# A change to a kernel

A Trainium2 kernel in Tile. Each change is traced through the code before it is run; then its result is given, and at the end why.

## The inputs

From the reference program:

~~~python
D_MODEL = 2048
BATCH = 1
SEQ = 256
DEPTH = 2
CHUNK = 64
Q_BLOCK = 128
D_MIX = D_MODEL
D_POOL = D_MIX // 2
D_DIFF = D_MIX - D_POOL
POOL_WINDOWS = (2, 4, 8, 16)
N_POOL_GROUPS = len(POOL_WINDOWS)
POOL_GROUP_DIM = D_POOL // N_POOL_GROUPS
DIFF_HEADS = 8
DIFF_V_DIM = D_DIFF // DIFF_HEADS
DIFF_QK_DIM = DIFF_V_DIM // 2
D_QK = DIFF_HEADS * 2 * DIFF_QK_DIM
D_IN = 2 * D_POOL + 2 * D_QK + 2 * D_DIFF
ROPE_THETA = 10000.0
EPS = 1e-6
NEG_INF = -1e30
kernel_name = "hybrid_pool_diffattn_sandwich_adaln"
_drawn_inputs = setup_inputs
def setup_inputs(seed: int = 0) -> dict:
    key = jax.random.key(seed)
    ks = jax.random.split(key, 20)
    f32 = jnp.float32
    nrm = lambda k, shape, s: jax.random.normal(k, shape, f32) * s
    x = jax.random.normal(ks[0], (BATCH, SEQ, D_MODEL), f32)
    c = jax.random.normal(ks[1], (BATCH, D_MODEL), f32)
    offset = jax.random.randint(ks[2], (BATCH, 1), 0, 8192, dtype=jnp.int32)
    positions = offset + jnp.arange(SEQ, dtype=jnp.int32)[None, :]
    return {
        "x": x,
        "c": c,
        "positions": positions,
        "w_ada": nrm(ks[3], (DEPTH, D_MODEL, 3 * D_MODEL), 0.1 * D_MODEL ** -0.5),
        "b_ada": nrm(ks[4], (DEPTH, 3 * D_MODEL), 0.01),
        "g_pre": 1.0 + nrm(ks[5], (DEPTH, D_MODEL), 0.02),
        "w_in": nrm(ks[6], (DEPTH, D_MODEL, D_IN), D_MODEL ** -0.5),
        "w_pool": nrm(ks[7], (DEPTH, N_POOL_GROUPS, POOL_GROUP_DIM, POOL_GROUP_DIM), POOL_GROUP_DIM ** -0.5),
        "pool_scale": 1.0 + nrm(ks[8], (DEPTH, D_POOL), 0.02),
        "lambda_q1": nrm(ks[9], (DEPTH, DIFF_QK_DIM), 0.1),
        "lambda_k1": nrm(ks[10], (DEPTH, DIFF_QK_DIM), 0.1),
        "lambda_q2": nrm(ks[11], (DEPTH, DIFF_QK_DIM), 0.1),
        "lambda_k2": nrm(ks[12], (DEPTH, DIFF_QK_DIM), 0.1),
        "subln_g": 1.0 + nrm(ks[13], (DEPTH, DIFF_V_DIM), 0.02),
        "w_out": nrm(ks[14], (DEPTH, D_MIX, D_MODEL), D_MIX ** -0.5),
        "g_post": 1.0 + nrm(ks[15], (DEPTH, D_MODEL), 0.02),
    }
def setup_inputs(seed=0):
    import zlib
    import numpy as np
    out = dict(_drawn_inputs(seed))
    spreads = {}
    factors = {'pool_scale': 3.661, 'lambda_q1': 3.883, 'subln_g': 3.893, 'g_post': 2.684}
    for name, (base, spread) in spreads.items():
        noise = np.random.default_rng([zlib.crc32(name.encode()), seed]).standard_normal(out[name].shape)
        drawn = base * np.exp(spread * noise) if base else spread * noise
        out[name] = __import__('jax').numpy.asarray(drawn.astype(out[name].dtype))
    for name, factor in factors.items():
        out[name] = (out[name] * factor).astype(out[name].dtype)
    return out
~~~

## The kernel

This version passes the check below.

~~~python
import math
from contextlib import ExitStack
import numpy as np
import concourse.bass as bass
import concourse.tile as tile
from concourse import mybir
from concourse._compat import with_exitstack
F32 = mybir.dt.float32
F32R = mybir.dt.float32r
BF16 = mybir.dt.bfloat16
I32 = mybir.dt.int32
AF = mybir.ActivationFunctionType
ALU = mybir.AluOpType
AX = mybir.AxisListType
PSUM = bass.MemoryType.PSUM
DEPTH = 2
S = 256
D = 2048
P = 128
NST = S // P
KT = D // P
NB = 512
H = 8
DQK = 64
HALF = 32
CHUNK = 64
WINDOWS = (2, 4, 8, 16)
EPS = 1e-6
NEG = -1e30
SCALE = 1.0 / math.sqrt(DQK)
LAM_INIT = [0.8 - 0.6 * math.exp(-0.3 * i) for i in range(DEPTH)]
INV_FREQ = (
    1.0, 0.7498942, 0.56234133, 0.4216965, 0.31622776, 0.23713736, 0.17782794, 0.13335215,
    0.1, 0.074989416, 0.05623413, 0.04216965, 0.03162278, 0.023713736, 0.017782794, 0.013335215,
    0.01, 0.0074989423, 0.0056234132, 0.004216965, 0.0031622779, 0.0023713738, 0.0017782794, 0.0013335214,
    0.001, 0.0007498942, 0.0005623413, 0.0004216965, 0.0003162278, 0.00023713738, 0.00017782794, 0.00013335215,
)
U, GP, Q, K, V, GD = (0, 1), (2, 3), (4, 5), (6, 7), (8, 9), (10, 11)
def _pi_parts():
    hi, lo = 2 * math.pi, 2.4492935982947064e-16
    parts, rem = [], hi
    for _ in range(5):
        q = 2.0 ** (math.floor(math.log2(rem)) - 7)
        p = math.floor(rem / q) * q
        parts.append(p)
        rem -= p
    last = parts[:2] + [(hi - parts[0] - parts[1]) + lo]
    return parts, last
class Unit:
    def __init__(self, w, l, nb, k, first, last, more):
        self.w, self.l, self.nb, self.k = w, l, nb, k
        self.first, self.last, self.more = first, last, more
        self.extras = []
        self.group, self.far, self.quiet = 0, False, False
class Watched:
    def __init__(self, clock, key, eng):
        self.clock, self.key, self.eng = clock, key, eng
    def __getattr__(self, name):
        f = getattr(self.eng, name)
        def call(*args, **kw):
            aps = [x for x in args if hasattr(x, "tensor")]
            named = {k: x for k, x in kw.items() if hasattr(x, "tensor")}
            outs = [named.pop(k) for k in ("out", "accum_out") if k in named]
            if "out" not in kw:
                outs.insert(0, aps.pop(0))
            table = [n for f, n in Clock.TABLES for x in args if type(x) is type(f) and x == f]
            self.clock.note(self.key, name, outs, aps + list(named.values()), "accum_out" in kw, table)
            return f(*args, **kw)
        return call
class Clock:
    ENGINES = ("tensor", "vector", "scalar", "gpsimd", "sync")
    COST = {"vector": (0.07, 1.05e-3, 0.01, 0.13), "scalar": (0.085, 0.86e-3, 0.13, 0.15), "gpsimd": (0.25, 2.3e-3, 0.0, 0.15)}
    TABLES = ((AF.Exp, 1), (AF.Silu, 2), (AF.Sin, 3))
    MB_US, LANDING = 0.40, 1.6
    COLD = (2.0, 3.4)
    RINGS = {"raw": 4, "ada": 3, "whi": 3, "wlo": 3, "acc": 4}
    def __init__(self, nc):
        self.now = dict.fromkeys(self.ENGINES, 0.0)
        self.wrote, self.used, self.last = {}, {}, 0.0
        self.link, self.table, self.rings, self.cold = 0.0, 0, {}, 0.0
        for k in self.ENGINES:
            setattr(self, k, Watched(self, k, getattr(nc, k)))
    @staticmethod
    def region(x):
        step = x.ap[0][0]
        p, f = divmod(x.offset, step) if step else (0, x.offset)
        n = x.tensor.name
        if n.startswith(("acc", "ps")):
            return n, 0, P, 0, 1
        return n, p, p + x.ap[0][1], f, f + 1 + sum(abs(s) * (c - 1) for s, c in x.ap[1:])
    @staticmethod
    def latest(d, x):
        n, p0, p1, f0, f1 = Clock.region(x)
        return max((e[4] for e in d.get(n, ()) if e[0] < p1 and p0 < e[1] and e[2] < f1 and f0 < e[3]), default=0.0)
    @staticmethod
    def mark(d, x, t):
        n, p0, p1, f0, f1 = Clock.region(x)
        d[n] = [e for e in d.get(n, ()) if not (p0 <= e[0] and e[1] <= p1 and f0 <= e[2] and e[3] <= f1 and e[4] <= t)]
        d[n].append((p0, p1, f0, f1, t))
    def tile(self, tag, name):
        if tag in self.RINGS:
            r = self.rings.setdefault(tag, [])
            if len(r) >= self.RINGS[tag]:
                old = r[-self.RINGS[tag]]
                t = max(e[4] for d in (self.used, self.wrote) for e in d.get(old, [(0,) * 5]))
                self.used[name] = [(0, P, 0, 1 << 20, t)]
            r.append(name)
    def note(self, key, op, outs, ins, total, table):
        size = lambda x: math.prod(x.shape[1:])
        outs, ins = ([x for x in xs if not x.tensor.name.startswith(("in_", "out_"))] for xs in (outs, ins))
        t = was = self.now[key]
        for x in ins:
            t = max(t, self.latest(self.wrote, x))
            if key != "tensor" and x.tensor.name.startswith(("acc", "ps")):
                t = max(t, self.latest(self.used, x))
        for x in outs:
            if key != "tensor" or not self.wrote.get(x.tensor.name):
                t = max(t, self.latest(self.used, x))
        if "dma" in op:
            self.now[key] = t + 0.35
            x = (outs + ins)[0]
            self.link = max(self.link, t + 0.8) + size(x) * x.shape[0] * 4e-6 / self.MB_US
            end, done = t, self.link + self.LANDING
        elif key == "tensor":
            n, dt, began = size(outs[0]), ins[-1].dtype, t
            if op == "transpose":
                t += 0.109
            elif dt == F32:
                t += max(0.109, 0.835e-3 * n) * (1 if ins[0].shape[0] == DQK else 2)
            else:
                t += 0.0135 + 0.4167e-3 * n if dt == F32R else 0.08
            if began - was > self.COLD[0]:
                self.cold = began + self.COLD[1]
            t = max(t, min(self.cold, 2 * t - began))
            end, done = t, t + 0.27
            self.now[key] = t
        else:
            fixed, each, accum, after = self.COST[key]
            if table and table[0] != self.table:
                self.table = table[0]
                t += 1.29
            t += fixed + each * max(size(x) for x in outs + ins) + total * accum
            end, done = t, t + after
            self.now[key] = t
        for x in ins:
            self.mark(self.used, x, end)
        for x in outs:
            self.mark(self.wrote, x, done)
            self.mark(self.used, x, done)
        self.last = max(self.last, done)
class Kern:
    def __init__(self, ctx, tc, a, out):
        self.tc, self.nc, self.a, self.out = tc, Clock(tc.nc), a, out
        pool = lambda name, bufs, **kw: ctx.enter_context(tc.tile_pool(name=name, bufs=bufs, **kw))
        self.cp = pool("cp", 1)
        self.sp = pool("sp", 2)
        self.zp = pool("zp", 12)
        self.hp = pool("hp", 9)
        self.rawp = pool("rawp", 4)
        self.wp = pool("wp", 3)
        self.adap = pool("adap", 3)
        self.tp = pool("tp", 4)
        self.pp = pool("pp", 2)
        self.accp = pool("accp", 4, space=PSUM)
        self.psp = pool("psp", 4, space=PSUM)
        self.dp = pool("dp", 2, space=bass.MemoryType.DRAM)
        self.names = 0
        self.live = 0
    def name(self, s):
        self.names += 1
        return f"{s}{self.names}"
    def t(self, pool, shape, tag, dt=F32, **kw):
        tile = pool.tile(shape, dt, tag=tag, name=self.name(tag), **kw)
        self.nc.tile(tag, tile.tensor.name)
        return tile
    def ps(self):
        self.live += 1
        return self.t(self.psp, [P, 512], "ps")
    def setup(self):
        nc, a, cp = self.nc, self.a, self.cp
        self.cb = self.t(cp, [P, D], "cb")
        nc.sync.dma_start(self.cb[0:1, :], a["c"])
        consts = self.t(cp, [P, HALF + P], "consts")
        nc.scalar.dma_start(consts, a["consts"])
        self.invf, self.ident = consts[:, :HALF], consts[:, HALF:]
        self.pos_i = self.t(cp, [P, NST], "posi", I32)
        nc.sync.dma_start(self.pos_i, a["positions"])
        self.cols = self.t(cp, [P, DEPTH, 89], "cols")
        nc.scalar.dma_start(self.cols, a["cols"])
        self.ones = self.t(cp, [1, P], "ones")
        nc.vector.memset(self.ones, 1.0)
        self.halfpi = self.t(cp, [P, 1], "halfpi")
        nc.vector.memset(self.halfpi, math.pi / 2)
        self.ind = self.t(cp, [P, P], "ind", BF16)
        nc.vector.memset(self.ind, 0.0)
        self.neg = self.t(cp, [P, 2, CHUNK], "neg", BF16)
        nc.vector.memset(self.neg, NEG)
        for m in range(2):
            nc.vector.memset(self.ind[m * DQK : m * DQK + 1, 0:CHUNK], 1.0)
        self.sqj = self.t(cp, [P, NB], "sqj", BF16)
        self.load_x()
        for j in range(4):
            b, c = self.ps(), self.cb[:, j * 512 : (j + 1) * 512]
            nc.tensor.matmul(b, self.ones, c[0:1, :], start=True, stop=True)
            nc.scalar.copy(c, b)
            if j == 2:
                self.xss = self.t(self.sp, [P, NST, 4], "xss")
                self.square(0, 0)
        self.live -= 4
        self.rope_angles()
        for i in range(1, 4):
            self.square(0, i, nc.vector)
        self.b1 = self.t(cp, [P, DEPTH, 32], "b1")
        nc.vector.tensor_scalar(self.b1, self.cols[:, :, 16:48], 1.0, None, op0=ALU.add)
        for l in range(DEPTH):
            sub = self.cols[:, l, 88:89]
            nc.vector.tensor_scalar(sub, sub, 1.0 - LAM_INIT[l], None, op0=ALU.mult)
        self.mod = [self.t(cp, [P, 2, 48], f"mod{l}") for l in range(DEPTH)]
        self.A = [self.t(cp, [P, KT], f"A{l}") for l in range(DEPTH)]
        self.B = [self.t(cp, [P, KT], f"B{l}") for l in range(DEPTH)]
    def load_x(self):
        self.x = [self.t(self.cp, [P, D], f"x{st}") for st in range(NST)]
        for st in range(NST):
            self.nc.sync.dma_start(self.x[st], self.a["x"][st * P : (st + 1) * P, :])
    def late_setup(self):
        nc, a, cp = self.nc, self.a, self.cp
        self.band = self.t(cp, [P, 4, 272], "band")
        nc.sync.dma_start(self.band, a["band"])
        lam = self.t(self.tp, [P, DEPTH, 4, DQK], "t2")
        nc.sync.dma_start(lam.rearrange("p l v d -> p (l v d)"), a["lam"].partition_broadcast(P))
        for _ in range(self.LAG):
            yield 0
        self.nlam = self.t(cp, [P, DEPTH], "nlam")
        prod = self.t(self.tp, [P, 2 * DEPTH, DQK], "t2")
        for l in range(DEPTH):
            for j in range(2):
                nc.vector.tensor_tensor(prod[:, 2 * l + j, :], lam[:, l, 2 * j, :], lam[:, l, 2 * j + 1, :], op=ALU.mult)
        dots = self.t(self.sp, [P, 2 * DEPTH], "lamdots")
        nc.vector.tensor_reduce(dots, prod, axis=AX.X, op=ALU.add)
        ex = self.t(self.sp, [P, DEPTH, 2], "lamexp")
        nc.scalar.activation(ex.rearrange("p l j -> p (l j)"), dots, AF.Exp)
        for l in range(DEPTH):
            nc.vector.scalar_tensor_tensor(
                self.nlam[:, l : l + 1], ex[:, l, 1:2], LAM_INIT[l], ex[:, l, 0:1], op0=ALU.subtract, op1=ALU.subtract
            )
    def rope_angles(self):
        nc, cp = self.nc, self.cp
        v = nc.vector
        W = NST * HALF
        ft, it = self.t(self.tp, [P, 5, W], "t2"), self.t(self.tp, [P, 2, W], "t2", I32)
        pos = self.t(cp, [P, NST], "posf")
        v.tensor_copy(pos, self.pos_i)
        ang, nf, nh, nl, mag = (ft[:, i, :] for i in range(5))
        ni, hi_i = it[:, 0, :], it[:, 1, :]
        for st in range(NST):
            v.tensor_scalar(ang[:, st * HALF : (st + 1) * HALF], self.invf, pos[:, st : st + 1], None, op0=ALU.mult)
        parts, last = _pi_parts()
        inv = 1.0 / (2 * math.pi)
        sh = 8192.0
        v.tensor_scalar(ni, ang, inv, None, op0=ALU.mult)
        v.tensor_copy(nf, ni)
        v.tensor_scalar(hi_i, nf, 1.0 / sh, None, op0=ALU.mult)
        v.tensor_copy(nh, hi_i)
        v.scalar_tensor_tensor(nl, nh, -sh, nf, op0=ALU.mult, op1=ALU.add)
        terms = [(41000.0 * sh * p, nh, sh * p) for p in parts] + [(sh / 2 * p, nl, p) for p in parts]
        terms.sort(key=lambda z: -z[0])
        for _, n, c in terms:
            v.scalar_tensor_tensor(ang, n, -c, ang, op0=ALU.mult, op1=ALU.add)
        v.tensor_scalar(ni, ang, inv, None, op0=ALU.mult)
        v.tensor_copy(nf, ni)
        for c in last:
            v.scalar_tensor_tensor(ang, nf, -c, ang, op0=ALU.mult, op1=ALU.add)
        v.scalar_tensor_tensor(mag, ang, -1.0, ang, op0=ALU.mult, op1=ALU.max)
        self.mag, self.ang = mag, ang
    def rope_sines(self):
        nc, cp = self.nc, self.cp
        mag, ang = self.mag, self.ang
        self.cos = [self.t(cp, [P, NST, HALF], f"cos{i}") for i in range(2)]
        self.sin = [self.t(cp, [P, NST, 2, HALF], f"sin{i}") for i in range(2)]
        cos, sin = self.cos[1], self.sin[1]
        nc.scalar.activation(cos.rearrange("p s d -> p (s d)"), mag, AF.Sin, bias=self.halfpi, scale=-1.0)
        a3 = ang.rearrange("p (s d) -> p s d", s=NST)
        nc.scalar.activation(sin[:, :, 1, :], a3, AF.Sin)
    def rope_tables(self):
        v, cos, sin = self.nc.vector, self.cos[1], self.sin[1]
        v.tensor_scalar(sin[:, :, 0, :], sin[:, :, 1, :], -1.0, None, op0=ALU.mult)
        v.tensor_scalar(self.cos[0], cos, SCALE, None, op0=ALU.mult)
        v.tensor_scalar(self.sin[0], sin, SCALE, None, op0=ALU.mult)
    def rsqrt(self, ss, n, mul, tag, end=None):
        v = self.nc.vector
        x, h = (self.t(self.sp, [P, n], tag + i) for i in "xh")
        yi = self.t(self.sp, [P, n], tag + "y", I32)
        y = yi.bitcast(F32)
        v.tensor_scalar(x, ss, 0.5 * mul, 0.5 * EPS, op0=ALU.mult, op1=ALU.add)
        yield y
        v.tensor_scalar(yi, x.bitcast(I32), -0.5, 0x5F3759DF - (1 << 22) - (1 << 31), op0=ALU.mult, op1=ALU.add)
        yield y
        for i in range(3):
            v.scalar_tensor_tensor(h, y, x, y, op0=ALU.mult, op1=ALU.mult) if n == 1 else v.tensor_tensor(h, y, y, op=ALU.mult)
            yield y
            if n > 1:
                v.tensor_tensor(h, h, x, op=ALU.mult)
                yield y
            if i == 2 and end is not None:
                v.tensor_tensor(y, y, end, op=ALU.mult)
            v.scalar_tensor_tensor(y, h, 1.5, y, op0=ALU.subtract, op1=ALU.mult)
            yield y
    def rms(self, parts, tag):
        s1 = self.t(self.sp, [P, 1], tag + "s")
        self.nc.vector.tensor_reduce(s1, parts, axis=AX.X, op=ALU.add)
        yield s1
        yield from self.rsqrt(s1, 1, 1.0 / D, tag)
    def together(self, *gens, lag=0):
        got, left, turn = [None] * len(gens), list(range(len(gens))), 0
        while left:
            for i in list(left):
                if turn >= i * lag:
                    try:
                        got[i] = next(gens[i])
                    except StopIteration:
                        left.remove(i)
            turn += 1
        return got
    def split(self, src, shape, hi_tag, lo_tag, pool):
        parts = [self.t(pool, shape, tag, F32R) for tag in (hi_tag, lo_tag)]
        self.split_into(*parts, src)
        return parts
    def split_into(self, hi, lo, src):
        self.nc.scalar.copy(hi, src)
        self.nc.vector.tensor_tensor(lo, src, hi.bitcast(F32), op=ALU.subtract)
    def ada_load(self, lead=False):
        if self.to_load:
            l, nt, i = self.to_load.pop(0)
            w = self.t(self.zp, [P, D // 2], "z") if lead else self.t(self.adap, [P, D // 2], "ada")
            self.nc.sync.dma_start(w, self.a["w_ada"][l, nt][:, i * D // 2 : (i + 1) * D // 2])
            self.loaded.append(w)
    def ada(self, l, nt, i, load=True):
        w = self.loaded.pop(0)
        self.nc.vector.scalar_tensor_tensor(
            w, w, 1.0, self.cb[:, i * D // 2 : (i + 1) * D // 2], op0=ALU.mult, op1=ALU.mult,
            accum_out=self.mod[l][:, i, nt : nt + 1],
        )
        if load:
            self.ada_load()
        if i and 16 <= nt < 32:
            self.ab(l, nt - 16)
            self.made[l] = nt - 15
            kp = (nt - 16) // 2
            if nt % 2 and l == self.l and kp not in self.begun:
                self.begin(self.begin_h(l, kp), True)
        if i and nt == 47:
            self.begin(self.gate(l), True)
    def ab(self, l, kt):
        v = self.nc.vector
        sl, m = slice(kt, kt + 1), self.mod[l]
        sc = slice(16 + kt, 17 + kt)
        v.scalar_tensor_tensor(self.A[l][:, sl], m[:, 0, sc], m[:, 1, sc], self.b1[:, l, sl], op0=ALU.add, op1=ALU.add)
        v.tensor_tensor(self.A[l][:, sl], self.A[l][:, sl], self.cols[:, l, 48 + kt : 49 + kt], op=ALU.mult)
        v.scalar_tensor_tensor(self.B[l][:, sl], m[:, 0, sl], m[:, 1, sl], self.cols[:, l, sl], op0=ALU.add, op1=ALU.add)
    def gate(self, l):
        nc = self.nc
        col = self.t(self.sp, [P, KT], "gcol")
        nc.vector.tensor_tensor(col, self.mod[l][:, 0, 32:48], self.mod[l][:, 1, 32:48], op=ALU.add)
        nc.vector.tensor_tensor(col, col, self.b1[:, l, 16:32], op=ALU.add)
        nc.vector.tensor_tensor(col, col, self.cols[:, l, 64:80], op=ALU.mult)
        yield 1
        b = self.ps()
        nc.tensor.transpose(b[0:KT, 0:P], col, self.ident)
        yield 0
        row = self.t(self.sp, [KT, P], "grow", bufs=1)
        nc.scalar.copy(row, b[0:KT, 0:P])
        self.live -= 1
        far = self.t(self.dp, [1, D], "gate")
        nc.sync.dma_start(far.rearrange("o (k p) -> (o k) p", p=P), row)
        while len(self.cat) < 4 or not self.pooled >= 4:
            yield 0
        self.G = self.t(self.cp, [P, D], "Gw")
        nc.sync.dma_start(self.G, far.partition_broadcast(P))
        self.G_made = True
    def square(self, st, j, eng=None):
        if eng:
            x, junk = self.x[st][:, j * 512 : (j + 1) * 512], self.t(self.tp, [P, NB], "t2")
            eng.scalar_tensor_tensor(junk, x, 1.0, x, op0=ALU.mult, op1=ALU.mult, accum_out=self.xss[:, st, j : j + 1])
            return
        self.nc.scalar.activation(
            self.sqj, self.x[st][:, j * 512 : (j + 1) * 512], AF.Square, accum_out=self.xss[:, st, j : j + 1]
        )
    def pre_norm(self):
        s1 = self.t(self.sp, [P, NST], "xs1")
        self.nc.vector.tensor_reduce(s1, self.xss, axis=AX.X, op=ALU.add)
        (r,) = self.together(self.rsqrt(s1, NST, 1.0 / D, "xr"))
        self.xr = [r[:, st : st + 1] for st in range(NST)]
    def begin_h(self, l, kp, lead=False):
        self.begun.add(kp)
        self.leading += lead
        return self.make_h(l, kp, lead)
    def make_h(self, l, kp, lead=False):
        nc = self.nc
        xn = self.t(self.tp, [P, NST, S], "t2")
        for st in range(NST):
            x = self.x[st][:, kp * S : (kp + 1) * S]
            if lead:
                nc.vector.tensor_scalar(xn[:, st, :], x, self.xr[st], None, op0=ALU.mult)
            else:
                nc.scalar.activation(xn[:, st, :], x, AF.Copy, scale=self.xr[st])
        yield 1
        b = self.ps()
        for i in range(2):
            for st in range(NST):
                nc.tensor.transpose(b[:, i * S + st * P : i * S + (st + 1) * P], xn[:, st, i * P : (i + 1) * P], self.ident)
        yield 0
        while self.leading and not lead:
            yield 0
        hf = self.t(self.tp, [P, 2, S], "hf", bufs=2)
        parts = [self.t(self.hp, [P, 2, S], tag, F32R) for tag in ("hhi", "hlo")]
        for i in range(2):
            kt = 2 * kp + i
            while kt >= self.made[l]:
                yield 0
            hi, lo = (p[:, i, :] for p in parts)
            for o in [hi, hf[:, i, :]] if lead else [hf[:, i, :]]:
                nc.scalar.activation(
                    o, b[:, i * S : (i + 1) * S], AF.Identity, bias=self.B[l][:, kt : kt + 1], scale=self.A[l][:, kt : kt + 1]
                )
            if lead:
                yield 0
                nc.vector.tensor_tensor(lo, hf[:, i, :], hi.bitcast(F32), op=ALU.subtract)
        self.live -= 1
        if lead:
            self.leading -= 1
        else:
            self.split_into(*parts, hf)
        self.h[kp] = parts
    def load(self, i):
        if i < len(self.seq):
            u = self.units[self.seq[i]]
            u.raw = self.t(self.rawp, [P, 2, NB], "raw")
            self.nc.sync.dma_start(u.raw, self.a[u.w][u.l, u.nb][:, u.k : u.k + 2, :])
    def mm(self, u, acc, sts=range(NST)):
        nc = self.nc
        hi, lo = u.parts
        kw = {"skip_group_check": True} if u.more else {}
        lh, ll = (self.h if u.w == "w_in" else self.cat)[u.k // 2]
        for i in range(2):
            order = [(st, p) for st in sts for p in ((lh, hi), (lh, lo), (ll, hi))]
            if u is self.units[0]:
                order = [(st, p) for p in ((lh, hi), (ll, hi), (lh, lo)) for st in sts]
            f = u.first and i == 0 and not u.more
            e = u.last and i == 1
            if u.w == "w_in" and u.nb in GP:
                self.mm_turned(u, acc, lh[:, i, :], ll[:, i, :], i, sts, f, e)
                continue
            seen = {st: 0 for st in sts}
            for st, (a, b) in order:
                seen[st] += 1
                nc.tensor.matmul(
                    acc[st], a[:, i, st * P : (st + 1) * P], b[:, i, :], start=f and seen[st] == 1, stop=e and seen[st] == 3, **kw
                )
    def mm_turned(self, u, acc, lh, ll, i, sts, f, e):
        hi, lo = (p[:, i, :] for p in u.parts)
        rows = slice(sts[0] * P, (sts[-1] + 1) * P)
        for n, (a, b) in enumerate(((lh, hi), (ll, hi), (lh, lo))):
            for ct in range(4):
                self.nc.tensor.matmul(
                    acc[ct // 2][:, ct % 2 * S + rows.start : ct % 2 * S + rows.stop], b[:, ct * P : (ct + 1) * P], a[:, rows],
                    start=f and n == 0 and ct % 2 == 0 and sts[0] == 0, stop=e and n == 2, skip_group_check=True,
                )
    def accs(self):
        return [self.t(self.accp, [P, NB], "acc") for _ in range(NST)]
    DEEP, RAW, ADA = 2, 4, 4
    BANKS = 4
    TODO = (1, 1)
    SLACK, AHEAD = 1.0, 0.5
    SHARE = True
    LATE, LAG = 10, 6
    QUIET = 7
    EARLY = (11.0, 8.0, 2.5, 2.5)
    START = [1, 2]
    RATE = {(0, 2): 0.82, (1, 2): 0.85, (0, 0): 0.92, (0, 1): 0.9, (1, 0): 0.8, (1, 1): 0.35}
    ORDERS = [[6, 0, 4, 8, 11, 5, 1, 7, 2, 10, 3, 9], [5, 2, 4, 7, 0, 3, 6, 1, 10, 11, 8, 9]]
    def plan(self):
        extras = []
        for l in range(DEPTH):
            for kt in range(KT):
                extras += [(l, nt, i) for nt in (kt, 16 + kt) for i in range(2)]
            extras += [(l, 32 + nt, i) for nt in range(KT) for i in range(2)]
        self.to_load = list(extras)
        units = []
        lead = []
        credit = 0.0
        kp_at = [[None] * 8 for _ in range(DEPTH)]
        def take(to):
            e = extras.pop(0)
            to.append(e)
            if e[2] and 16 <= e[1] < 32 and e[1] % 2:
                kp_at[e[0]][(e[1] - 16) // 2] = len(units) + 3
        while kp_at[0][self.START[0] - 1] is None:
            take(lead)
        for i in range(8):
            if kp_at[0][i]:
                kp_at[0][i] = 0
        for l in range(DEPTH):
            done, ended, first = [0] * 12, [], len(units)
            if l:
                kp_at[l] = [None if t is None else 0 for t in kp_at[l]]
            while len(ended) < 12:
                for b in range(12):
                    if done[b] == 8:
                        continue
                    av = sum(1 for t in kp_at[l] if t is not None and t <= len(units))
                    if av <= done[b]:
                        while kp_at[l][done[b]] is None:
                            take(units[-1].extras)
                        av = done[b] + 1
                    for kp in range(done[b], av):
                        u = Unit("w_in", l, b, 2 * kp, kp == done[b], kp == av - 1, done[b] > 0)
                        u.end = av == 8
                        units.append(u)
                        credit = min(credit + self.RATE[l, 2 if extras and extras[0][1] >= 32 else 0], 2)
                        u.quiet = l > 0 and len(units) <= first + 4
                        while credit >= 1 and extras and not u.quiet:
                            take(u.extras)
                            credit -= 1
                    done[b] = av
                    if av == 8:
                        ended.append(b)
            block = dict(zip(ended, self.ORDERS[l]))
            for u in units:
                if u.w == "w_in" and u.l == l:
                    u.nb = block[u.nb]
            out = [(nb, 0, 4) for nb in range(4)] + [(nb, 4, 8) for nb in (2, 3, 0, 1)]
            for nb, k0, k1 in out:
                if nb == 2 and k0:
                    while extras and extras[0][0] == l:
                        take(units[-2].extras)
                for kp in range(k0, k1):
                    last = kp == k1 - 1 and (k1 == 8 or nb < 2)
                    u = Unit("w_out", l, nb, 2 * kp, kp == 0 or kp == k0 and nb < 2, last, nb < 2 and k0 > 0)
                    u.end = kp == 7
                    units.append(u)
                    credit = min(credit + self.RATE[l, 1], 2)
                    if k0 and nb == 1:
                        u.group, u.far = 2 * l + 1, True
                    u.quiet = k0 == 4 and 4 * (2, 3, 0, 1).index(nb) + kp - 4 >= 12 - self.QUIET
                    while credit >= 1 and extras and not u.quiet:
                        take(u.extras)
                        credit -= 1
            while l + 1 < DEPTH and kp_at[l + 1][self.START[l + 1] - 1] is None:
                take(units[-9].extras)
        for i, u in enumerate(units):
            u.when = i - self.DEEP
        for l in range(1, DEPTH):
            i = next(i for i, u in enumerate(units) if u.l == l)
            for u in units[i : i + 4]:
                u.group = 2 * l
            units[i + 3].far = True
            units[i].when, units[i + 1].when, units[i + 2].when = i - 5, i - 4, i - 3
            units[i + 4].when = units[i + 5].when = i + 3.5
        for i, u in enumerate(units):
            if u.far and u.w == "w_out" and not units[i - 1].far:
                for v, ahead in zip(units[i : i + 4], self.EARLY):
                    v.when = i - ahead
        self.seq = sorted(range(len(units)), key=lambda i: (units[i].when, i))
        return lead, units
    def run(self):
        lead, self.units = self.plan()
        self.loaded, self.side, self.due, self.todo = [], [], {}, []
        self.made, self.leading = [0] * DEPTH, 0
        self.at, self.needs, self.pairs, self.turning, self.pools, self.turned_a = 0, {}, 0, False, False, False
        self.setup()
        self.begin_layer(0)
        for i in range(len(lead)):
            if i == len(lead) - 1:
                self.load(0)
            self.ada_load(True)
        for i in range(1, self.RAW):
            self.load(i)
            if i <= self.ADA:
                self.ada_load()
        for i, e in enumerate(lead):
            if i == 1:
                for j in range(4):
                    self.square(1, j)
                self.rope_sines()
            if i == 2:
                self.pre_norm()
            if i == 5:
                for kp in range(self.START[0]):
                    self.begin(self.begin_h(0, kp, True))
            if i == len(lead) - 1:
                self.advance(slack=99)
                self.begin_split(self.units[0])
                self.cut = 0
                self.end_split(self.units[0])
            self.ada(*e, load=False)
            self.advance(slack=99)
            if i == 5:
                self.rope_tables()
        while self.side:
            self.advance(slack=99)
        self.split_to(-1)
        for l in range(DEPTH):
            self.layer(l)
    def split_to(self, t):
        while self.cut < len(self.seq) and self.units[self.seq[self.cut]].when <= t:
            u = self.units[self.seq[self.cut]]
            self.begin_split(u)
            self.end_split(u)
    def begin_split(self, u):
        where = [(self.zp, "z")] * 2 if u.far else [(self.wp, "whi"), (self.wp, "wlo")]
        u.parts = [self.t(pool, [P, 2, NB], tag, F32R) for pool, tag in where]
        self.nc.scalar.copy(u.parts[0], u.raw)
    def end_split(self, u):
        self.nc.vector.tensor_tensor(u.parts[1], u.raw, u.parts[0].bitcast(F32), op=ALU.subtract)
        self.load(self.cut + self.RAW)
        self.cut += 1
    def advance(self, force=False, slack=None):
        slack = self.SLACK if slack is None else slack
        moved = False
        for g in list(self.side):
            while g in self.needs and self.fits(g) and self.due[g] <= self.nc.now["tensor"] + slack:
                moved |= self.step(g)
                if self.needs.get(g, 0) >= 0:
                    break
        if force and not moved:
            for g in sorted(self.side, key=lambda g: self.due.get(g, 0)):
                if self.fits(g) and self.step(g):
                    return
            if self.todo:
                self.ada(*self.todo.pop(0))
    def begin(self, g, first=False):
        self.due[g] = max(self.nc.now["scalar"], self.nc.now["vector"])
        self.side.insert(0 if first else len(self.side), g)
        self.step(g)
    def fits(self, g):
        return self.live + abs(self.needs[g]) <= self.BANKS
    def step(self, g):
        self.nc.last = 0.0
        try:
            self.needs[g] = next(g)
            self.due[g] = max(self.nc.last, self.due.get(g, 0))
        except StopIteration:
            self.needs.pop(g, None)
            self.side.remove(g)
        return self.nc.last > 0
    def drain(self, cond):
        while not cond():
            self.advance(True)
    def slot(self):
        i = self.at
        u = self.units[i]
        self.start(i)
        nxt = self.units[i + 1] if i + 1 < len(self.units) else None
        if nxt and u.last and nxt.first and nxt.w == u.w and nxt.l == u.l and nxt.more:
            self.preload(i + 1)
        self.mm(u, self.acc[u.w, u.nb])
        self.at += 1
        self.over(u)
    def start(self, i):
        u = self.units[i]
        self.split_to(i)
        if self.after:
            self.after.pop(0)()
        if u.first and (u.w, u.nb) not in self.acc:
            self.preload(i)
    def over(self, u):
        if u.last:
            self.after.append(lambda: (self.end_visit if u.w == "w_in" else self.end_out)(u))
    def group(self):
        us = [u for u in self.units[self.at :] if u.group == self.units[self.at].group]
        for u in us:
            self.start(self.at)
            self.mm(u, self.acc[u.w, u.nb], [0])
            self.at += 1
        yield
        for u in us:
            self.mm(u, self.acc[u.w, u.nb], [1])
        yield us
    def beside(self, u):
        self.advance()
        self.todo += u.extras
        while self.todo and (self.nc.now["vector"] <= self.nc.now["tensor"] + self.AHEAD or len(self.todo) > self.put_off()):
            self.ada(*self.todo.pop(0))
    def put_off(self):
        l, nt, _ = self.todo[0]
        left = sum(u.l == self.l for u in self.units[self.at :])
        return min(self.TODO[l == self.l and nt < 32], left - 5)
    def preload(self, i):
        u = self.units[i]
        self.acc[u.w, u.nb] = acc = self.accs()
        if u.more:
            z = self.z if u.w == "w_in" else self.y
            for st in range(NST):
                if st and u.last and self.SHARE:
                    self.nc.vector.tensor_copy(acc[st], z[u.nb][:, st, :])
                else:
                    self.nc.scalar.copy(acc[st], z[u.nb][:, st, :])
    def begin_layer(self, l):
        self.l = l
        self.h, self.begun = {}, set()
        self.wps = self.t(self.cp, [P, 8, S], "Gw")
        self.done, self.turned, self.pooled = set(), set(), 0
        self.z, self.y, self.acc, self.after = {}, {}, {}, []
        self.cat = {}
        self.G_made = False
        self.n = 0
    def layer(self, l):
        while self.units[self.at].w == "w_in":
            u = self.units[self.at]
            self.drain(lambda: u.k // 2 in self.h)
            self.slot()
            self.beside(u)
            self.n += 1
            if self.n == self.LATE and l == 0:
                self.begin(self.late_setup())
            if self.n == self.LATE + 8:
                self.begin(self.load_pool_weights(l))
        while self.after:
            self.after.pop(0)()
        self.tail(l)
    def end_visit(self, u):
        nc, nb = self.nc, u.nb
        acc = self.acc.pop(("w_in", nb))
        if u.k // 2 == 0 or nb not in self.z:
            self.z[nb] = self.t(self.zp, [P, NST, NB], "z")
        z = self.z[nb]
        if u.end and nb in Q + K:
            self.rope(nb, acc)
        else:
            for st in range(NST):
                nc.scalar.activation(z[:, st, :], acc[st], AF.Silu if nb in GP + GD and u.end else AF.Copy)
        if u.end:
            self.done.add(nb)
            self.finished(u.l, nb)
    def load_pool_weights(self, l):
        for g in range(4):
            self.nc.sync.dma_start(self.wps[:, 2 * g : 2 * g + 2, :], self.a["w_pool"][l][:, 2 * g : 2 * g + 2, :])
            yield 0
    def finished(self, l, nb):
        for b in range(2):
            if nb in (U[b], GP[b]) and {U[b], GP[b]} <= self.done:
                for g in range(2 * b, 2 * b + 2):
                    self.begin(self.pool_group(l, g))
            if nb in (Q[b], K[b], V[b], GD[b]) and {Q[b], K[b], V[b], GD[b]} <= self.done:
                for hp in range(2 * b, 2 * b + 2):
                    self.begin(self.heads(l, hp))
    def rope(self, nb, acc):
        nc, v = self.nc, self.nc.vector
        z = self.z[nb]
        self.drain(lambda: not self.turning)
        self.turning = True
        cos, sin = (x[0 if nb in Q else 1] for x in (self.cos, self.sin))
        def turn():
            rot = []
            for st in range(NST):
                zz = acc[st].rearrange("p (g e d) -> p g e d", e=2, d=HALF)
                t1 = self.t(self.tp, [P, 8, 2, HALF], "rt", bufs=3)
                t2 = self.t(self.tp, [P, 8, 2, HALF], "rt", bufs=3)
                cosb = cos[:, st, :].unsqueeze(1).to_broadcast([P, 16, HALF])
                v.tensor_tensor(t1.rearrange("p g e d -> p (g e) d"), zz.rearrange("p g e d -> p (g e) d"), cosb, op=ALU.mult)
                for e in range(2):
                    sb = sin[:, st, e, :].unsqueeze(1).to_broadcast([P, 8, HALF])
                    v.tensor_tensor(t2[:, :, e, :], zz[:, :, 1 - e, :], sb, op=ALU.mult)
                v.tensor_tensor(t1, t1, t2, op=ALU.add)
                rot.append(t1.rearrange("p g e d -> p (g e d)"))
            for st in range(NST):
                yield 1
                b = self.ps()
                for h in range(4):
                    nc.tensor.transpose(b[:, h * P : (h + 1) * P], rot[st][:, h * P : (h + 1) * P], self.ident)
                yield 0
                nc.scalar.copy(z[:, st, :], b)
                self.live -= 1
            self.turning = False
            self.turned.add(nb)
        self.begin(turn(), True)
    def heads(self, l, hp):
        nc, v = self.nc, self.nc.vector
        blk, h0 = hp // 2, 2 * (hp % 2)
        qT, kT, vz, gz = (self.z[i[blk]] for i in (Q, K, V, GD))
        sm = lambda tag, n, dt=F32: self.t(self.sp, [P, n], tag, dt)
        nm, s, rs = sm("nm", 8), sm("s", 8), sm("rs", 8)
        while self.pairs >= 2 or not {Q[blk], K[blk]} <= self.turned:
            yield 0
        self.pairs += 1
        p, bank = [], {}
        for h in range(2):
            yield -2 if h else 2
            c = slice((h0 + h) * P, (h0 + h + 1) * P)
            maps = [(m, slice(m * DQK, (m + 1) * DQK)) for m in range(2)]
            for m, _ in maps:
                bank[h, m] = self.ps()
            for t, o in ((0, slice(0, P)), (1, slice(P, 3 * P))):
                for m, r in maps:
                    nc.tensor.matmul(
                        bank[h, m][:, o], qT[r, t, c], kT[r, 0 : t + 1, c], start=t == 0, stop=False, skip_group_check=True
                    )
            for m, r in maps:
                o = bank[h, m].rearrange("p (t k) -> p t k", t=2)[:, :, CHUNK:P]
                nc.tensor.matmul(o, self.ind[r, :], self.neg[r, :, :], start=False, stop=True, skip_group_check=True)
            yield 0
            p0 = self.t(self.tp, [P, 2, P], "t1")
            p1 = self.t(self.tp, [P, 2, S], "t2")
            p.append((p0, p1))
            for m in range(2):
                b = bank[h, m]
                parts = ((0, b[:, 0:P]), (1, b[:, P : 3 * P]))
                e = [slice(4 * h + 2 * t + m, 4 * h + 2 * t + m + 1) for t in range(2)]
                for t, o in parts:
                    v.tensor_reduce(nm[:, e[t]], o, axis=AX.X, op=ALU.max, negate=True)
                for t, o in parts:
                    nc.scalar.activation(p[h][t][:, m, :], o, AF.Exp, bias=nm[:, e[t]], accum_out=s[:, e[t]])
                self.live -= 1
        v.reciprocal(rs, s)
        s2 = s.rearrange("p (j m) -> p j m", m=2)
        r2 = rs.rearrange("p (j m) -> p j m", m=2)
        co = sm("co", 4)
        v.scalar_tensor_tensor(co, s2[:, :, 0], self.nlam[:, l : l + 1], r2[:, :, 1], op0=ALU.mult, op1=ALU.mult)
        for h in range(2):
            for t in range(2):
                q = p[h][t]
                a = co[:, 2 * h + t : 2 * h + t + 1]
                v.scalar_tensor_tensor(q[:, 0, :], q[:, 1, :], a, q[:, 0, :], op0=ALU.mult, op1=ALU.add)
        yield 2
        bt = [self.ps() for _ in range(2)]
        for h in range(2):
            for t in range(2):
                for j in range(t + 1):
                    nc.tensor.transpose(bt[h][:, (t + j) * P : (t + j + 1) * P], p[h][t][:, 0, j * P : (j + 1) * P], self.ident)
        self.pairs -= 1
        yield 0
        while self.turned_a:
            yield 0
        self.turned_a = True
        aT = [self.t(self.pp, [P, 3, P], "aT") for _ in range(2)]
        for h in range(2):
            nc.scalar.copy(aT[h].rearrange("p i q -> p (i q)"), bt[h][:, 0 : 3 * P])
        self.live -= 2
        yield 1
        self.turned_a = False
        av = self.ps()
        for h in range(2):
            hs = slice((h0 + h) * P, (h0 + h + 1) * P)
            o = av[:, 2 * h * P : (2 * h + 1) * P]
            nc.tensor.matmul(o, aT[h][:, 0, :], vz[:, 0, hs], start=True, stop=True)
            o = av[:, (2 * h + 1) * P : (2 * h + 2) * P]
            nc.tensor.matmul(o, aT[h][:, 1, :], vz[:, 0, hs], start=True, stop=False)
            nc.tensor.matmul(o, aT[h][:, 2, :], vz[:, 1, hs], start=False, stop=True)
        yield 0
        ss = sm("ass", 4)
        for i in range(4):
            nc.scalar.activation(
                self.sqj[:, i * P : (i + 1) * P], av[:, i * P : (i + 1) * P], AF.Square, scale=rs[:, 2 * i : 2 * i + 1],
                accum_out=ss[:, i : i + 1],
            )
        yield 0
        (f,) = self.together(self.rsqrt(ss, 4, 1.0 / P, "ar", r2[:, :, 0]))
        for i in range(4):
            h, t = i // 2, i % 2
            g = gz[:, t, (h0 + h) * P : (h0 + h + 1) * P]
            v.scalar_tensor_tensor(g, av[:, i * P : (i + 1) * P], f[:, i : i + 1], g, op0=ALU.mult, op1=ALU.mult)
        self.live -= 1
        yield from self.make_cat(gz, h0, 4 + hp, self.cols[:, l, 88:89])
    def make_cat(self, z, c0, kp, scale):
        nc = self.nc
        yield 1
        b = self.ps()
        for i in range(2):
            for st in range(NST):
                nc.tensor.transpose(
                    b[:, i * S + st * P : i * S + (st + 1) * P], z[:, st, (c0 + i) * P : (c0 + i + 1) * P], self.ident
                )
        yield 0
        self.live -= 1
        hi, lo = (self.t(self.hp, [P, 2, S], tag, F32R) for tag in ("hhi", "hlo"))
        b = b.rearrange("p (i s) -> p i s", i=2)
        nc.scalar.activation(hi, b, AF.Copy, scale=scale)
        nc.vector.scalar_tensor_tensor(lo, b, scale, hi.bitcast(F32), op0=ALU.mult, op1=ALU.subtract)
        self.cat[kp] = hi, lo
    def pool_group(self, l, g):
        nc = self.nc
        half, gg = g // 2, g % 2
        u, gp = self.z[U[half]], self.z[GP[half]]
        yield 1
        b = self.ps()
        for ct in range(2):
            c = slice((2 * gg + ct) * P, (2 * gg + ct + 1) * P)
            o = b[:, ct * S : (ct + 1) * S]
            bd = self.band[:, g, :]
            nc.tensor.matmul(o[:, 0 : P + 16], u[:, 0, c], bd[:, 0 : P + 16], start=True, stop=False, skip_group_check=True)
            nc.tensor.matmul(o[:, P:S], u[:, 1, c], bd[:, P + 16 :], start=False, stop=True, skip_group_check=True)
        yield 0
        while self.pools:
            yield 0
        self.pools = True
        pt = self.t(self.tp, [P, 2, S], "hf", bufs=2)
        nc.scalar.copy(pt.rearrange("p c s -> p (c s)"), b)
        self.live -= 1
        yield 1
        m = self.ps()
        for dt in range(2):
            for ct in range(2):
                nc.tensor.matmul(
                    m[:, dt * S : (dt + 1) * S], self.wps[:, 2 * g + ct, dt * P : (dt + 1) * P], pt[:, ct, :],
                    start=ct == 0, stop=ct == 1,
                )
        self.pools = False
        self.pooled += 1
        yield 0
        for dt in range(2):
            zz = gp[:, gg, dt * S : (dt + 1) * S]
            nc.vector.scalar_tensor_tensor(
                zz, m[:, dt * S : (dt + 1) * S], self.cols[:, l, 80 + 2 * g + dt : 81 + 2 * g + dt], zz, op0=ALU.mult, op1=ALU.mult
            )
        self.live -= 1
        hi, lo = parts = [self.t(self.hp, [P, 2, S], tag, F32R) for tag in ("hhi", "hlo")]
        self.split_into(hi, lo, gp[:, gg, :].rearrange("p (d s) -> p d s", d=2))
        self.cat[g] = parts
    def end_out(self, u):
        acc = self.acc.pop(("w_out", u.nb))
        self.y[u.nb] = self.t(self.zp, [P, NST, NB], "z")
        for st in range(NST):
            if u.end:
                self.end_y(u.nb, acc, st)
            else:
                self.nc.scalar.copy(self.y[u.nb][:, st, :], acc[st])
    def end_y(self, nb, acc, st):
        nc = self.nc
        nc.scalar.activation(self.sqj, acc[st], AF.Square, accum_out=self.yss[:, st, nb : nb + 1])
        nc.vector.tensor_tensor(self.y[nb][:, st, :], acc[st], self.G[:, nb * NB : (nb + 1) * NB], op=ALU.mult)
    def residual(self, l, st, y, r, blocks):
        nc = self.nc
        for nb in blocks:
            c = slice(nb * NB, (nb + 1) * NB)
            nc.vector.scalar_tensor_tensor(self.x[st][:, c], y[nb][:, st, :], r, self.x[st][:, c], op0=ALU.mult, op1=ALU.add)
            if l == DEPTH - 1:
                nc.sync.dma_start(self.out[st * P : (st + 1) * P, c], self.x[st][:, c])
    def half_h(self, l, st):
        nc, v = self.nc, self.nc.vector
        xn, b = {}, {}
        for kp in self.lead:
            xn[kp] = self.t(self.tp, [P, S], "t1")
            v.tensor_scalar(xn[kp], self.x[st][:, kp * S : (kp + 1) * S], self.xr[st], None, op0=ALU.mult)
        for kp in self.lead:
            b[kp] = self.ps()
            for i in range(2):
                nc.tensor.transpose(b[kp][:, i * P : (i + 1) * P], xn[kp][:, i * P : (i + 1) * P], self.ident)
        yield
        for kp in self.lead:
            hf = self.t(self.tp, [P, 2, P], "t1")
            for i in range(2):
                kt = 2 * kp + i
                nc.scalar.activation(
                    hf[:, i, :], b[kp][:, i * P : (i + 1) * P], AF.Identity,
                    bias=self.B[l][:, kt : kt + 1], scale=self.A[l][:, kt : kt + 1],
                )
            self.live -= 1
            hi, lo = (p[:, :, st * P : (st + 1) * P] for p in self.h[kp])
            nc.scalar.copy(hi, hf)
            yield
            v.tensor_tensor(lo, hf, hi.bitcast(F32), op=ALU.subtract)
    def tail(self, l):
        self.yss = self.t(self.sp, [P, NST, 4], "yss")
        while not self.units[self.at].group:
            u = self.units[self.at]
            self.drain(lambda: u.k // 2 in self.cat)
            if u.end:
                self.drain(lambda: self.G_made)
            self.slot()
            self.beside(u)
        self.turn_over(l)
    def turn_over(self, l):
        more = l + 1 < DEPTH
        nc, y, nb, yss = self.nc, self.y, self.units[self.at].nb, self.yss
        g = self.group()
        next(g)
        acc = self.acc["w_out", nb]
        y[nb] = self.t(self.zp, [P, NST, NB], "z")
        self.end_y(nb, acc, 0)
        next(g)
        self.xss = self.t(self.sp, [P, NST, 4], "xss")
        order = [2, 3, 0, 1]
        (r,) = self.together(self.rms(yss[:, 0, :], "ya"))
        self.residual(l, 0, y, r, order)
        if not more:
            self.end_y(nb, acc, 1)
            (r,) = self.together(self.rms(yss[:, 1, :], "yb"))
            self.residual(l, 1, y, r, order)
            return
        for j in order[:2]:
            self.square(0, j)
        self.end_y(nb, acc, 1)
        self.square(0, order[2])
        self.square(0, order[3], nc.vector)
        r, x0 = self.together(self.rms(yss[:, 1, :], "yb"), self.rms(self.xss[:, 0, :], "xa"), lag=1)
        self.begin_layer(l + 1)
        l += 1
        us = [u for u in self.units[self.at :] if u.group == 2 * l]
        self.begin_split(us[-1])
        self.lead = sorted({u.k // 2 for u in us})
        self.begun.update(self.lead)
        for kp in self.lead:
            self.h[kp] = [self.t(self.hp, [P, 2, S], tag, F32R) for tag in ("hhi", "hlo")]
        self.xr = [x0, None]
        half = self.half_h(l, 0)
        next(half)
        for i, j in enumerate(order):
            self.residual(l - 1, 1, y, r, [j])
            next(half, None)
            if i < 3:
                self.square(1, j)
        self.square(1, order[3], nc.vector)
        self.end_split(us[-1])
        for _ in half:
            pass
        g = self.group()
        next(g)
        (self.xr[1],) = self.together(self.rms(self.xss[:, 1, :], "xb"))
        for _ in self.half_h(l, 1):
            pass
        us = next(g)
        for kp in range(self.made[l] // 2):
            if kp not in self.begun:
                self.begin(self.begin_h(l, kp))
        for u in us:
            self.over(u)
        self.after.pop(0)()
        self.split_to(self.at - 0.5)
        for u in us:
            self.beside(u)
        self.n += len(us)
@with_exitstack
def tile_trunk(ctx: ExitStack, tc: tile.TileContext, a, out):
    ctx.enter_context(tc.manual_schedule())
    Kern(ctx, tc, a, out).run()
def _constants():
    s = np.arange(S)
    band = np.zeros((4, S, S), np.float32)
    for g, w in enumerate(WINDOWS):
        d = s[None, :] - s[:, None]
        cnt = np.minimum(s + 1, w).astype(np.float32)
        band[g] = np.where((d >= 0) & (d < w), np.float32(1) / cnt[None, :], np.float32(0)) - np.eye(S, dtype=np.float32)
    blocks = np.concatenate([band[:, :P, : P + 16], band[:, P:, P:]], axis=2)
    return {
        "consts": np.concatenate([np.broadcast_to(np.array(INV_FREQ, np.float32), (P, HALF)), np.eye(P, dtype=np.float32)], axis=1),
        "band": blocks.transpose(1, 0, 2),
    }
def kernel(**inputs):
    import concourse.bacc as bacc
    from concourse.bass_utils import run_bass_kernel_spmd
    i = {k: np.asarray(v) for k, v in inputs.items()}
    cols = lambda v: v.reshape(DEPTH, -1, P).transpose(2, 0, 1)
    host = {
        "x": i["x"].reshape(S, D),
        "c": i["c"].reshape(1, D),
        "positions": i["positions"].reshape(NST, P).T,
        "cols": np.concatenate([cols(i[k]) for k in ("b_ada", "g_pre", "g_post", "pool_scale", "subln_g")], axis=2),
        "lam": np.stack([i[k] for k in ("lambda_q1", "lambda_k1", "lambda_q2", "lambda_k2")], axis=1).reshape(1, -1),
        "w_ada": i["w_ada"].transpose(0, 2, 1).reshape(DEPTH, 48, P, D),
        "w_in": i["w_in"].reshape(DEPTH, KT, P, 12, NB).transpose(0, 3, 2, 1, 4),
        "w_out": i["w_out"].reshape(DEPTH, KT, P, 4, NB).transpose(0, 3, 2, 1, 4),
        "w_pool": i["w_pool"].reshape(DEPTH, 4, 2, P, S).transpose(0, 3, 1, 2, 4).reshape(DEPTH, P, 8, S),
        **_constants(),
    }
    host = {k: np.ascontiguousarray(v) for k, v in host.items()}
    nc = bacc.Bacc("TRN2", target_bir_lowering=False, num_devices=1)
    arrays, args = {}, {}
    for k, v in host.items():
        arrays[f"in_{k}"] = v
        args[k] = nc.dram_tensor(f"in_{k}", v.shape, mybir.dt.from_np(v.dtype), kind="ExternalInput").ap()
    out = nc.dram_tensor("out_0", (S, D), F32, kind="ExternalOutput").ap()
    with tile.TileContext(nc) as tc:
        tile_trunk(tc, args, out)
    r = run_bass_kernel_spmd(nc, [arrays], core_ids=[0])
    return np.asarray(r.results[0]["out_0"]).reshape(1, S, D)
~~~

## The check

Each version is built for the chip and then run in the instruction-level simulator with its race detector on. The run must end, and the outputs must be finite and agree with the reference within bounds. A version can fail by a data race, a semaphore race, a deadlock, NaN or inf, wrong values, a read of memory that it has not written, or a refusal by the build. The simulator fills memory that was never written with NaN and refuses most reads of bytes that still belong to an earlier tile. Tile gives a tile its slot at its first write; tiles of one tag take their slots in the order in which the code first writes them, while other ready work may be reordered; a deadlock over slots is found when the kernel is built. The race detector takes semaphore waits and drains, with what follows from them, as order. Queue order serves between TensorE's matmuls and transposes, except in the row-tile case below; on another engine it does not order a compute instruction's write after an earlier compute instruction's read, whatever the distance. It also counts as data races, when nothing orders them, two engines on one PSUM bank and 32-partition quadrant, reads included; two matmuls from different row tiles of one tiling mode into one bank and quadrant; and two Pool instructions in which different Q7 cores both read or both write the same 16 partitions, the cores being counted from each operand's start partition. A wait on an engine's compute instruction covers its earlier compute instructions. Most reads of SBUF or PSUM bytes last written under another tensor's name are refused, padding included.

## Change 1, to the kernel above

~~~diff
--- before.py
+++ after.py
@@ -469,7 +469,7 @@
         return [self.t(self.accp, [P, NB], "acc") for _ in range(NST)]
     DEEP, RAW, ADA = 2, 4, 4
     BANKS = 4
-    TODO = (1, 1)
+    TODO = (8, 1)
     SLACK, AHEAD = 1.0, 0.5
     SHARE = True
     LATE, LAG = 10, 6
~~~

### Trace

1. Hunk 1: `TODO` goes from `(1, 1)` to `(8, 1)`. It is read only in `put_off`. No shape, pool size or instruction is added. It moves the emission point of `ada` calls (tag `ada`, bufs 3; `mod`, `A`, `B`, `gcol`; `self.made`; `begin_h`; `gate`) and, through `Clock`, the timing of the side generators.

2. `put_off` returns `min(self.TODO[l == self.l and nt < 32], left - 5)`. Index 0, now 8, applies to next-layer items and to gate items (`nt >= 32`). Current-layer shift and scale items keep 1. `beside` may now hold up to 8 items while the vector clock is over 0.5 ahead of the tensor clock.

3. Ring `ada`. Each `ada` pops `loaded` and, unless it is called with `load=False` as in the prologue, calls `ada_load`. The prologue runs `range(1, 4)` with `i <= 4`, so 3 loads for 3 slots. `todo` is FIFO, so loads and uses stay paired in plan order. Load n+3 reuses the slot freed by the vector op of item n, which is always emitted just before it. Deferral keeps that pairing.

4. Can `G` be read before it is written? `tail` has `if u.end: self.drain(lambda: self.G_made)`. `gate` begins at `i and nt == 47`. The plan puts the remaining gate items on `units[-2]` before nb 2, k0 4, which is three `beside` calls ahead of the first `end` unit. With up to 8 still held, `advance(True)` reaches `if self.todo: self.ada(...)` when no side generator moves. `step` returns `nc.last > 0`, so idle spinning generators do not block the pop. FIFO order puts nt 32..47 before `gate` reads `mod[l][:, :, 32:48]`. `G` takes tag `Gw` only after `pooled >= 4`, so after the last reads of `wps`. This closes.

5. Next-layer items at the end of layer 0. Out units are o0..o31, and o28..o31 form the group. After `at += 1`, `left` is 31−j for oj, so the cap `left - 5` is 8 at o18, 3 at o23, 1 at o25, 0 at o26 and −1 at o27. At o26 the cap is 0, so `todo` is emptied under both settings. With cap −1, `while self.todo` stops on empty. `quiet` holds for index ≥ 5, that is from o21, so no credit items arrive later. The forced items go on `units[-9]` = o23. `made[1]` at `turn_over` is therefore the same as before.

6. `half_h` reads `A[l]` and `B[l]` without checking `made`. `START[1] = 2` guarantees that items up to nt 19 are planned, and step 5 shows them emitted by o26. `for kp in range(self.made[l] // 2)` sees the same count. Layer-1 items popped during layer 0 have `l != self.l`, so they do not call `begin_h`.

7. Layer-0 items with nt < 32 come first in `extras` and use cap 1, so `h` production in layer 0 is governed as before. Gate items behind them only lengthen the list, which forces pops sooner. `drain(u.k // 2 in self.h)` also pops under force. In layer 1 the leftover nt < 32 items likewise use cap 1. Its gate items are forced by the `G_made` drain, and nothing follows nt 47.

8. Could a changed interleave deadlock over slots? The `ps` ring has 4 slots and `fits` counts `live` against `BANKS = 4`. The count does not say which slot is free, so it matters how Tile assigns slots. Tile's scheduler allocates from a free pool, and each generator that yields a positive need writes its bank straight after `self.ps()`. `gate` holds one bank for one step and releases it with `self.live -= 1`. `t1`/`t2` (4 slots) are guarded by `pairs >= 2`, plus `xn`, `lam` and `prod`. In `pool_group` `hf` is guarded by `pools`; `aT` is guarded by `turned_a` and `rt` by `turning`. The small `sp` tags (`nm`, `s`, `rs`, 2 slots) are created before the `pairs` wait but first written after it. `pairs -= 1` comes before the `Square` and `rsqrt` reads of `rs`, so a third pair could write `s`/`rs` while two earlier pairs still have reads to emit. That would wait on later vector work and form a cycle. Whether it arises depends on `Clock` values, which cannot be fully run by hand. Gate items (credit near 0.82 per unit) do overlap the heads phase, so the vector clock there shifts. `due` times follow each generator's own progress, so pair 1 normally ends well before pair 3 reaches its exps.

9. `hhi`/`hlo` have 9 slots, with 8 `h` tiles live until the last `w_in` unit. More than one `cat` written early would wait on matmuls not yet emitted. In layer 0, U0, U1 and GP0 end at positions 2, 7 and 9, so pool groups 0 and 1 start three blocks before the end. Their final allocations are timing-dependent. Slots free once the readers of each `h[kp]` are done. Deferring `ada` lets the vector clock run slightly earlier, which could advance these groups. This remains possible but is not shown. PSUM races between engines are not newly opened, because Tile orders same-bank pairs of engines.

10. No fault is certain. The riskiest access is `half_h` reading `A[1]`/`B[1]` unchecked, and the `left - 5` cap closes it. A build-time slot deadlock from the altered interleave (steps 8 and 9) is possible but unproven. The forecast is a pass.

Verdict before the run: it passes the check (chance of passing: 77 in 100).

### Result

The version deadlocked.

~~~text
DeadlockException: Deadlock detected!
Tile raw1534_7351 (needed by I-7352, InstDMACopy from kernel.py::68) is waiting for a slot of tag 'raw' of pool 'rawp' (bufs=4); all of that tag's slots are held by raw1501_7189, raw1508_7225, raw1513_7253, raw1524_7296.
Tile rs1448_6963 (needed by I-7332, InstReciprocal from kernel.py::68) is waiting for a slot of tag 'rs' of pool 'sp' (bufs=2); all of that tag's slots are held by rs1435_6918, rs1438_6921.
If the tiles on a line above must be live at the same time, raise bufs= for their tag or give some of them another tag.
  line 1072, in kernel: with tile.TileContext(nc) as tc:
~~~

## Trying a fix

Step 8 found it: rs1448 is the third pair's tile, stopped at its reciprocal I-7332, and rs1435 and rs1438 are the two slots' holders. The raw1534 line likely only follows from that stall. Each layer has four pairs; ass also crosses a yield, so both tags get four slots.

~~~diff
--- before.py
+++ after.py
@@ -780,5 +780,5 @@
         qT, kT, vz, gz = (self.z[i[blk]] for i in (Q, K, V, GD))
         sm = lambda tag, n, dt=F32: self.t(self.sp, [P, n], tag, dt)
-        nm, s, rs = sm("nm", 8), sm("s", 8), sm("rs", 8)
+        nm, s, rs = sm("nm", 8), sm("s", 8), self.t(self.sp, [P, 8], "rs", bufs=4)
         while self.pairs >= 2 or not {Q[blk], K[blk]} <= self.turned:
             yield 0
@@ -848,5 +848,5 @@
             nc.tensor.matmul(o, aT[h][:, 2, :], vz[:, 1, hs], start=False, stop=True)
         yield 0
-        ss = sm("ass", 4)
+        ss = self.t(self.sp, [P, 4], "ass", bufs=4)
         for i in range(4):
             nc.scalar.activation(
~~~

Four slots cover every rs and ass of a layer, and tail drains all of cat before the next layer's heads begin, so neither tag can wait on a later read. The cost is about 128 bytes per partition, with nearly 2 KiB estimated free. Clock does not model these tags, so the emission order stays. The remaining risk is a deadlock that this one hid, such as hhi or hlo with nine slots. Chance of passing: 85 in 100.

The patched version passed the check.

The pass confirms that the two hunks together end the deadlock and that none hid behind it; the patched version was not run on a chip. The patch cures the fault for the check and adds no order. It gives up a little SBUF and keeps the overlap and `TODO = (8, 1)`. Neither hunk was tested alone; the message names only `rs`, so the need for the `ass` hunk is not proven. The SBUF total stayed an estimate.

## Why change 1 failed

A slot frees only after its tile's last access, for `rs` a read. The Trainium skill, "PSUM — Partial Sum Buffer", states that VectorE's queue is strict FIFO, and `tc.manual_schedule()` in `tile_trunk` keeps its instructions in the order in which the code emits them, so a write there cannot wait for a read emitted behind it. `self.pairs -= 1` comes before the last reads of `rs`, in `Square` and `rsqrt`. With `TODO = (1, 1)` only the `Clock` timing kept enough distance; the exact step order was not run.

On a chip. The build stops while the instructions are being ordered, so no program exists and nothing reaches a chip.

The trace in hindsight. Step 8 named the cycle, then dismissed it: "pair 1 normally ends well before pair 3 reaches its exps". That margin was assumed and never counted. After `self.pairs -= 1` the old pair needs at least four more steps to its last `rs` read, gated by `turned_a` and `fits`. The new pair needs five steps to `v.reciprocal` and takes banks that the old pair needs. Layer 1's `ORDERS` ends 8, 9, so there all four pairs start close together. No line closed this, so step 10 had no ground to rank `half_h` as riskiest.

Two corrections. In step 8, `s` is safe, because its last reads precede `self.pairs -= 1`. Step 4's "three `beside` calls" is five, o14 to o18.

Step 9's `hhi`/`hlo` suspicion did not come true: the patched version keeps those 9 slots and passes. Its premise that 8 `h` tiles stay live "until the last `w_in` unit" is false: `plan` visits all twelve blocks with the first `kp` before it comes back for the later ones, so `h[0]` has its last read at the end of that first round.

To carry over. When a change only retimes interleaved generators in a manually scheduled kernel, check for each shared tag that the admission counter is released after the tile's last access and admits no more tiles than the tag has slots. If it does not, and `bufs` is below the number of tiles of that tag that can be live at once, treat a slot deadlock as open.
